# A change to a kernel

A Trainium2 kernel in raw Bass. Each change is traced through the code before it is run; then its result is given, and at the end why.

## The inputs

From the reference program:

~~~python
D_MODEL = 1024
BATCH = 1
SEQ = 256
DEPTH = 1
PLE_DIM = 256
D_CONF = D_MODEL // 2
D_SC = D_MODEL // 2
N_GROUPS_CONF = 8
N_GROUPS_SC = 8
CONF_KERNEL = 31
SC_KERNEL = 3
FFN_KERNEL = 3
D_FF = 2816
EPS = 1e-6
W_IN_COLS = 2 * D_CONF + 3 * D_SC + 2 * D_MODEL
HEAD_DIM = 64
SWA_Q_HEADS = 8
SWA_KV_HEADS = 2
SWA_GROUP = SWA_Q_HEADS // SWA_KV_HEADS
WINDOW = 128
DIFF_HEADS = 4
DIFF_V_DIM = 2 * HEAD_DIM
SWA_WIDTH = SWA_Q_HEADS * HEAD_DIM
DIFF_WIDTH = DIFF_HEADS * DIFF_V_DIM
MIX_WIDTH = SWA_WIDTH + DIFF_WIDTH
QA_COLS = SWA_Q_HEADS * HEAD_DIM
KA_COLS = SWA_KV_HEADS * HEAD_DIM
VA_COLS = SWA_KV_HEADS * HEAD_DIM
QB_COLS = DIFF_HEADS * 2 * HEAD_DIM
KB_COLS = DIFF_HEADS * 2 * HEAD_DIM
VB_COLS = DIFF_HEADS * DIFF_V_DIM
IN_COLS = QA_COLS + KA_COLS + VA_COLS + QB_COLS + KB_COLS + VB_COLS
Q_BLOCK = 128
D_FF_2 = 4 * D_MODEL
CONV_WIDTH = 3
_drawn_inputs = setup_inputs
def setup_inputs(seed=0):
    out = dict(first_inputs(seed))
    for name, value in second_inputs(seed + 1).items():
        if name != "x":
            out[name + "_2"] = value
    return out
def setup_inputs(seed=0):
    import zlib
    import numpy as np
    out = dict(_drawn_inputs(seed))
    spreads = {}
    factors = {'b_gate': 8.0,
     'ln_a_b': 4.768,
     'conv_f_b': 4.076,
     'g_ple': 5.335,
     'diff_lq1_2': 6.161,
     'diff_lk1_2': 5.218,
     'conv_b_2': 3.421,
     'diff_lq2_2': 64.0,
     'diff_lk2_2': 64.0}
    for name, (base, spread) in spreads.items():
        noise = np.random.default_rng([zlib.crc32(name.encode()), seed]).standard_normal(out[name].shape)
        drawn = base * np.exp(spread * noise) if base else spread * noise
        out[name] = __import__('jax').numpy.asarray(drawn.astype(out[name].dtype))
    for name, factor in factors.items():
        out[name] = (out[name] * factor).astype(out[name].dtype)
    return out
~~~

## The kernel

This version passes the check below. Parts that the changes do not touch are left out, as marked.

~~~python
import math
from contextlib import ExitStack
import numpy as np
import concourse.bass as bass
from concourse import mybir
P = 128
TOK = 256
D = 1024
DC = D // P
D_CONF = D_SC = 512
CK = D_CONF // P
TAPS_A, TAPS_B, TAPS_F = 31, 3, 3
# ... lines 13 to 33 left out
RING = 4
SQ_RING = 6
LEAD = 3
# ... lines 37 to 89 left out
for _step in STEPS:
    _tiles = [IN2_TILES[_step["unit"]]] if _step["unit"] is not None else []
    _y_tiles = [("y", _c) for _c in _step["y_chunks"][:1] if _c < LATE_Y]
    _v_tiles = [("v_T", _step["v_trans"])] if _step["v_trans"] is not None else []
# ... lines 94 to 97 left out
CHUNK0 = {}
_n = 0
for _name, _chunks in [("h_in", DC), ("s", CK), ("a", CK), ("mix", DC), ("f", FC), ("y", DC), ("f2", FC2)]:
    CHUNK0[_name] = _n
    _n += _chunks
# ... lines 103 to 108 stand in the diff
SQ, ADD = {}, {}
for _name in NORMS:
    for _c in range(CK if _name == "ln" else DC):
        for _key in [("final", _c), ("final_g", _c)] if _name == "final" else [(_name, _c)]:
            SQ[_key] = len(SQ) + 1
            if _name != "up2" and 0 < _c < (CK if _name == "ln" else DC) - (_name not in ALL_ADDED):
                ADD[_key] = len(ADD) + 1
SQ_SRC0 = {"up": 0, "gate": DC, "final": 2 * DC, "up2": 3 * DC}
SCALES = {"in": 1, "up": 2, "gate": 3, "final": 4, "up2": 5}
SCALED0 = {"in": 0, "up": IN_DEFERRED, "gate": IN_DEFERRED + 2 * FC,
           "up2": IN_DEFERRED + 2 * FC + DC}
TAP0 = {"up": 0, "up2": FC}
# ... lines 121 to 130 stand in the diff
    if u < UNIT0["b_out"]:
        return 4 <= u and (u % 2 == 1 or u % RING == 0 and u > IN_DEFERRED)
    if u < UNIT0["up"]:
        return u % 2 == 1 and u not in (UNIT0["ple"] + 1, UNIT0["ple"] + 3)
    if UNIT0["gate"] + LEAD <= u < UNIT0["in2"] or u == UNIT0["down"] + LEAD:
        return False
    return u % RING == 3 and u != UNIT0["up"] + LEAD
VEC_COLS = [("g_mix", DC), ("b_gate", 2 * DC), ("conv_a_w", CK * TAPS_A), ("conv_a_b", CK),
            ("ln_a_g", CK), ("ln_a_b", CK), ("conv_b_w", CK * TAPS_B), ("g_ffn", DC),
# ... lines 140 to 157 left out
MAPS = [("swa", h, 0) for h in SWA_ORDER] + [("diff", h, m) for h in range(4) for m in range(2)]
# ... lines 159 to 183 left out
        r[t] = ("src_ready", CHUNK0["y"] + tile[1] + (2 if tile[1] < 4 else 1)) if tile[0] == "y" else \
# ... lines 185 to 187 left out
def build(nc, d):
# ... lines 189 to 191 left out
    with ExitStack() as ctx:
# ... lines 193 to 228 left out
        h_hi = sb("h_hi", [P, DC, TOK], f32r)
# ... lines 230 to 244 left out
        last_sq = sb("last_sq", [P, 2, TOK])
        scales = sb("scales", [P, 2, TOK])
        ev = [sb(f"ev{i}", [P, TOK]) for i in range(4)]
# ... lines 248 to 266 left out
        cv_pad = place("cv_pad", [P, CK, TOK + TAPS_B - 1])
# ... lines 268 to 285 left out
        row_sum = place("row_sum", [P, 16, 2])
        rden = place("rden", [P, 16, 2])
        y_ss = place("y_ss", [P, 5, 2])
        y_ms, y_rstd = place("y_ms", [P, 5, 2]), place("y_rstd", [P, 5, 2])
# ... lines 290 to 295 stand in the diff
            if c >= LATE_Y:
                return late_y[(c - LATE_Y) % 2][:, 0:TOK]
            half = c % 2 if c < 4 else 0
            return bank[IN2_TILE["y", c - half] % RING][:, half * TOK:(half + 1) * TOK]
        def vcol(name, i):
# ... lines 301 to 308 stand in the diff
            return slice(HALF * half, HALF * half + HALF)
        def block_cols(m):
            if m < N_SWA:
                return ((0, P + 1), (PIECE, 3 * PIECE - 2))
# ... lines 313 to 318 left out
        vec_in, const_in, p_in = sem("vec_in"), sem("const_in"), sem("p_in")
        raw_in = [sem(f"raw_in{i}") for i in range(RING)]
        hi_ready = sem("hi_ready")
        lo_ready = [sem(f"lo_ready{i}") for i in range(RING)]
        unit_done = sem("unit_done")
        src_ready = sem("src_ready")
        op_hi, op_lo = sem("op_hi"), sem("op_lo")
        p_hi_ready, p_lo_ready = sem("p_hi_ready"), sem("p_lo_ready")
        sq_src = sem("sq_src")
        sq_ready = sem("sq_ready")
# ... lines 329 to 331 left out
        ms_ready = sem("ms_ready")
        ms_step = sem("ms_step")
        pow_step = sem("pow_step")
        scales_ready = sem("scales_ready")
# ... lines 336 to 338 left out
        scaled = sem("scaled")
        gg_ready = sem("gg_ready")
        rstd_ready = sem("rstd_ready")
# ... lines 342 to 345 left out
        sig_ready = sem("sig_ready")
        pad_ready = sem("pad_ready")
# ... lines 348 to 357 left out
        taps_done = sem("taps_done")
        gelu_ready = sem("gelu_ready")
        res_step = sem("res_step")
        pg_ready = sem("pg_ready")
        copied = sem("copied")
# ... lines 363 to 383 left out
        def slot(u):
            return u % RING
# ... lines 386 to 397 left out
        def _(sp):
            def load(name, i, wait, col=0):
                s, n = wait
                if n is not None:
                    sp.wait_ge(lo_ready[s], n)
# ... lines 403 to 417 left out
            sp.dma_start(vec[:], d["vec"]).then_inc(vec_in, 16)
# ... lines 419 to 422 left out
            for name, units, _ in PHASES:
# ... lines 424 to 435 left out
                if name == "gate":
                    sp.wait_ge(unit_done, UNIT0["gate"])
                    sp.dma_start(dist[:], d["dist"].rearrange("p (c t) -> p c t", c=2)
                                 ).then_inc(dist_in, 16)
                if name == "up2":
                    sp.wait_ge(unit_done, UNIT0["up2"])
                    sp.dma_start(post_gain[:], d["post_gain"].partition_broadcast(P)
                                 ).then_inc(post_gain_in, 16)
            for n in range(4):
                b, half = divmod(n, 2)
                sp.wait_ge(out_ready, n + 1)
                sp.dma_start(d["out"].rearrange("p (b n) -> p b n", b=2)[:, b, o_cols(half)],
                             X_tok[:, b, o_cols(half)]).then_inc(stored, 16)
            sp.wait_ge(stored, 16 * 4)
        @block.gpsimd
        def _(pool):
            nc.gpsimd.memset(minus_half[:], -0.5).then_inc(pool_const, 1)
            pool.wait_ge(pool_const, 1)
            def rest_of_unit(u, it=0, blocks=None):
                if u < N_UNITS and on_pool(u):
# ... lines 456 to 458 left out
                    nc.gpsimd.tensor_tensor(w_lo[s][:, cols], raw[s][:, cols],
                                            w_hi[s][:, cols].bitcast(f32), ALU.subtract
                                            ).then_inc(lo_ready[s], 1)
            def add_square(name, c):
# ... lines 463 to 465 left out
                pool.wait_ge(sq_ready, SQ[name, c])
# ... lines 467 to 471 left out
            def power(name):
                pool.wait_ge(ms_ready, NORM[name] + 1)
                nc.gpsimd.tensor_tensor(rstd[:, 0:2], mean_sq[:, 0:2], minus_half[:, 0:2], ALU.pow
                                        ).then_inc(rstd_ready, 1)
            def fill_pads():
                pool.wait_ge(unit_done, UNIT0["gate"])
# ... lines 478 to 480 left out
                for col in (P, 2 * PIECE - 2):
                    nc.gpsimd.tensor_copy(
                        score[:, 0:N_SWA, col].rearrange("p (j g) -> p j g", g=2),
# ... lines 484 to 489 stand in the diff
                    pool.wait_ge(p_hi_ready, c + 1)
                    nc.gpsimd.tensor_tensor(p_lo[:, c, :], p_raw[:, c, :],
                                            p_hi[:, c, :].bitcast(f32), ALU.subtract
# ... lines 493 to 495 left out
            rest_of_unit(UNIT0["b_out"] - 1 + LEAD)
            rest_of_unit(UNIT0["b_out"] + LEAD)
            power("ln")
            for u in range(UNIT0["b_out"] + 1, UNIT0["o"]):
                rest_of_unit(u + LEAD)
            for c in range(DC):
                rest_of_unit(UNIT0["o"] + c + LEAD)
                add_square("up", c)
            for j in range(RING):
                rest_of_unit(UNIT0["up"] + j + LEAD)
# ... lines 506 to 529 left out
            pool.wait_ge(ms_ready, NORM["final"] + 1)
# ... lines 531 to 533 left out
            nc.gpsimd.tensor_tensor(rstd_in2[:], rstd[:, 0:2], rstd[:, 2:4], ALU.mult
                                    ).then_inc(rstd_ready, 1)
            for n, step in enumerate(STEPS):
# ... lines 537 to 543 left out
                if 3 <= n < 3 + DC:
                    c = n - 3
                    if c == 0:
                        pool.wait_ge(h_lo_ready, DEFERRED0["in2"] + DC)
                        pool.wait_ge(scales_ready, SCALES["final"])
                        pool.wait_ge(vec_in, 16)
                    nc.gpsimd.tensor_scalar(X[:, c, :], X[:, c, :], vcol("g_final", c), None,
                                            ALU.mult).then_inc(x_final, 1)
# ... lines 552 to 561 left out
            pool.wait_ge(sq_src, SQ_SRC0["up2"] + 1)
            for c in range(1, DC):
                pool.wait_ge(res_step, DC + c + 1)
                nc.gpsimd.tensor_tensor(X[:, c, :], tmp[c % 4][:], X[:, c, :], ALU.add
                                        ).then_inc(sq_src, 1)
# ... lines 567 to 581 left out
        def _(act):
            def round_unit(u, it=0, blocks=None):
# ... lines 584 to 586 left out
                if on_side(u):
                    act.wait_ge(unit_done, UNIT0["out2"])
                elif u >= RING:
                    act.wait_ge(unit_done, RING * it + (u - RING + 1))
                nc.scalar.activation(hi_of(u)[:, cols], raw[s][:, cols], ACT.Copy).then_inc(hi_ready, 1)
            def ahead(u):
                if u + LEAD < N_UNITS:
                    round_unit(u + LEAD)
            def square(name, c, source, scale=1.0):
# ... lines 596 to 611 left out
                nc.scalar.activation(to, source, ACT.Square, scale=scale).then_inc(sq_ready, 1)
            def gained(name, c, gain):
                nc.scalar.activation((h2_hi if name in ("in", "in2") else h_hi)[:, c, :],
                                     X[:, c, :], ACT.Copy, scale=gain).then_inc(h_hi_ready, 1)
            def gained_and_squared(norm, name, c, gain):
                act.wait_ge(sq_src, SQ_SRC0[norm] + c + 1)
                gained(name, c, gain)
                square(norm, c, X[:, c, :])
            def keep_scales(name, parts=1):
                act.wait_ge(rbc_ready, NORM[name] + 1)
                nc.scalar.activation(scales[:, 0:parts, :].rearrange("p s t -> p (s t)"),
                                     rbc[:, 0:parts * TOK], ACT.Copy).then_inc(scales_ready, 1)
            def round_chunk(n, hi):
                act.wait_ge(src_ready, n + 1)
                nc.scalar.activation(hi, src[n % 2][:], ACT.Copy).then_inc(op_hi, 1)
# ... lines 627 to 633 stand in the diff
                act.wait_ge(x_in[c // 2], 16)
                gained("in", c, g_first[:, c:c + 1])
            for u in (1, 2):
                round_unit(u)
            for n in range(DC // 2):
                to = sumsq[:].rearrange("p s t -> p (s t)") if n == 0 else sq_pair[n - 1][:]
                nc.scalar.activation(to, X[:, 2 * n:2 * n + 2, :].rearrange("p c t -> p (c t)"),
# ... lines 641 to 657 stand in the diff
            act.wait_ge(p_in, 16)
            for c in range(2):
                nc.scalar.activation(p_hi[:, c, :], p_raw[:, c, :], ACT.Copy
                                     ).then_inc(p_hi_ready, 1)
            for i in range(CK):
                for r in range(3):
                    u = 8 + 3 * i + r
                    ahead(u)
                    if r == 0 and i > 0:
                        round_s(i - 1)
# ... lines 668 to 674 stand in the diff
                u = 20 + n
                ahead(u)
                if n == 0:
                    round_s(CK - 1)
                if u == LN_MEAN + 1:
                    for c in range(CK):
                        act.wait_ge(ln_step, c + 1)
# ... lines 682 to 688 stand in the diff
                nc.scalar.activation(branch[:, 2 * i:2 * i + 2, :].rearrange("p c t -> p (c t)"),
                                     bank[slot(TILE0["ple"] + i)][:], ACT.Copy
                                     ).then_inc(branch_ready, 1)
            def silu_sigmoid(c):
                act.wait_ge(ln_step, CK + c + 1)
                nc.scalar.activation(ev[c][:], conv[:, c, :], ACT.Sigmoid,
                                     bias=vcol("ln_a_b", c), scale=vcol("ln_a_g", c)
                                     ).then_inc(silu_ready, 1)
            def round_a(c):
                round_chunk(CHUNK0["a"] + c, a_hi[:, c, :])
# ... lines 699 to 713 left out
            for i in range(4):
                ahead(UNIT0["a_out"] + i)
                act.wait_ge(src_ready, CHUNK0["mix"] + 2 * i + 2)
                nc.scalar.activation(h2_hi[:, 2 * i:2 * i + 2, :].rearrange("p c t -> p (c t)"),
                                     bank[slot(TILE0["a_out"] + i)][:], ACT.Copy).then_inc(op_hi, 2)
# ... lines 719 to 721 left out
            def round_hidden(n0, j, q):
                act.wait_ge(src_ready, j + (n0 + 1))
                nc.scalar.activation(f_hi[:, ds(j, 1), :], src[q][:], ACT.Copy).then_inc(op_hi, 1)
            def gelu(name, j, q, per_pair):
                act.wait_ge(taps_done, 2 * per_pair * j + (TAPS_DONE0[name] + 2))
                nc.scalar.activation(ev[q][:], cg[q][:], ACT.Gelu_apprx_tanh).then_inc(gelu_ready, 1)
            def feed_forward(name, it, value_conv, w, b, first=False, last_blocks=None):
                base, t0, n0 = UNIT0[name], TILE0[name], FF_CHUNK0[name]
                per_pair = 2 if value_conv else 1
                for n in range(RING):
# ... lines 732 to 742 left out
                    if r == 0 or value_conv:
                        act.wait_ge(scaled, RING * it + (SCALED0[name] + n + 1))
# ... lines 745 to 770 left out
            for c in range(DC):
# ... lines 772 to 778 left out
                act.wait_ge(scaled, SCALED0["gate"] + c + 1)
                tile = bank[slot(TILE0["gate"] + c)][:, 0:TOK]
                nc.scalar.activation(tile, tile, ACT.Sigmoid).then_inc(pg_ready, 1)
# ... lines 782 to 787 left out
            def copy_v(i):
# ... lines 789 to 791 left out
                nc.scalar.activation(to, bank[slot(IN2_TILE["v_T", i])][:, 0:TOK].rearrange(
                    "p (b n) -> p b n", b=2), ACT.Copy).then_inc(v_ready, 1)
# ... lines 794 to 805 left out
            def y_squares(i):
                act.wait_ge(y_done, 2 * (8 if i == 0 else 8 + 2 * i))
                for b in range(2):
                    part = y_a[:, b, :] if i == 0 else y_b[:, b, P * (i - 1):P * i]
# ... lines 810 to 836 left out
            def keep_branch(name, norm, c, unit, gain):
                act.wait_ge(unit_done, unit + 1)
# ... lines 839 to 860 left out
            def o_squares(half, b):
                if b == 0:
                    act.wait_ge(half_done, half + 1)
                else:
                    act.wait_ge(unit_done, UNIT0["down2"] + 16 * (half + 1))
                if half or b:
                    act.wait_ge(o_ss_done, 2 * half + b)
                nc.scalar.activation(o_sq[:], o_tile(half, b)[:], ACT.Square, scale=D ** -0.5,
                                     accum_out=o_ss[:, b, half:half + 1]).then_inc(o_ss_done, 1)
# ... lines 870 to 880 left out
        def _(dve):
            def rest_of_unit(u, it=0, blocks=None):
# ... lines 883 to 887 left out
                nc.vector.tensor_tensor(lo_of(u)[:, cols], raw[s][:, cols],
                                        hi_of(u)[:, cols].bitcast(f32), ALU.subtract
                                        ).then_inc(lo_ready[s], 1)
            def ahead(u):
                if u + LEAD < N_UNITS:
                    rest_of_unit(u + LEAD)
            def gained_rest(name, c, gain):
                hi, lo = (h2_hi, h2_lo) if name in ("in", "in2") else (h_hi, h_lo)
# ... lines 896 to 899 left out
            def add_squares(name):
                for c in range(1, DC - 1):
                    n = ADD[name, c]
                    dve.wait_ge(sq_ready, SQ[name, c])
# ... lines 904 to 907 left out
            def mean_square(name):
                dve.wait_ge(stat_ready, NORM[name] + 1)
                first = nc.vector.tensor_scalar(mean_sq[:, 0:2], stat[:, 0:2], EPS, None, ALU.add)
                if name != "final":
                    first.then_inc(ms_ready, 1)
# ... lines 913 to 915 left out
                nc.vector.reciprocal(inv_ms[:], mean_sq[:, 0:2]).then_inc(ms_step, 1)
                dve.wait_ge(ms_step, 2)
                nc.vector.tensor_tensor(mean_sq[:, 2:4], stat[:, 2:4], inv_ms[:], ALU.mult
                                        ).then_inc(ms_step, 1)
# ... lines 920 to 925 stand in the diff
                    dve.wait_ge(scales_ready, SCALES[name])
                tile = bank[slot(t)][:, 0:TOK]
                nc.vector.tensor_tensor(tile, tile, scales[:, 0, :], ALU.mult).then_inc(scaled, 1)
            def src_free(n):
                if n >= 2:
                    dve.wait_ge(op_lo, n - 1)
            def rest_of_chunk(n, hi, lo):
                dve.wait_ge(op_hi, n + 1)
                nc.vector.tensor_tensor(lo, src[n % 2][:], hi.bitcast(f32), ALU.subtract
# ... lines 935 to 938 left out
            for i in (0, 1):
                nc.vector.memset(a_pad[i][:, 0:TAPS_A - 1], 0.0).then_inc(memset_done, 1)
            nc.vector.memset(cv_pad[:, :, 0:TAPS_B - 1], 0.0).then_inc(memset_done, 1)
# ... lines 942 to 947 left out
            for n in range(1, DC // 2):
                dve.wait_ge(sq_ready, 2 * n + 2)
# ... lines 950 to 953 left out
            def conv_steps(first, last):
                for n in range(first, min(last, 2 * TAPS_A)):
                    pair, k = divmod(n, TAPS_A)
                    tap = TAPS_A - 1 if k == 0 else k - 1
                    for r in range(2):
                        i = 2 * pair + r
                        w = vcol("conv_a_w", i * TAPS_A + tap)
                        if k == 0:
                            dve.wait_ge(pad_ready, i + 1)
                            nc.vector.tensor_scalar(conv[:, i, :], a_pad[i][:, tap:tap + TOK],
                                                    w, vcol("conv_a_b", i), ALU.mult, ALU.add
                                                    ).then_inc(conv_step, 1)
                        else:
                            dve.wait_ge(conv_step, 2 * n + r - 1)
                            nc.vector.scalar_tensor_tensor(conv[:, i, :], a_pad[i][:, tap:tap + TOK],
                                                           w, conv[:, i, :], ALU.mult, ALU.add
                                                           ).then_inc(conv_step, 1)
            def conv_beside(u):
                first = sum(CONV_STEPS[:u])
# ... lines 973 to 1007 stand in the diff
                                        ALU.subtract).then_inc(op_lo, 1)
            for i in range(CK):
                for r in range(3):
                    u = 8 + 3 * i + r
                    ahead(u)
# ... lines 1013 to 1019 stand in the diff
                        dve.wait_ge(unit_done, u + 1)
                        nc.vector.tensor_tensor(s_tile(i), s_tile(i), sconv[:, i % 2, :], ALU.mult
                                                ).then_inc(src_ready, 1)
                    conv_beside(u)
# ... lines 1024 to 1030 stand in the diff
                                                ).then_inc(sconv_step, 1)
                        for tap in (0, 1):
                            dve.wait_ge(sconv_step, 3 * i + 1 + tap)
                            nc.vector.scalar_tensor_tensor(sc if tap == 0 else sconv[:, i % 2, :],
                                                           cv_pad[:, i, tap:tap + TOK],
                                                           vcol("conv_b_w", 3 * i + tap), sc,
                                                           ALU.mult, ALU.add).then_inc(sconv_step, 1)
            for n in range(2 * DC):
                ahead(20 + n)
                conv_beside(20 + n)
                if n == 0:
                    rest_s(CK - 1)
            def gate_branch(i):
                dve.wait_ge(unit_done, UNIT0["b_out"] + i + 1)
# ... lines 1045 to 1062 left out
            def affine(c):
                dve.wait_ge(ln_step, CK + c + 1)
                nc.vector.tensor_scalar(tmp[c][:], conv[:, c, :], vcol("ln_a_g", c),
                                        vcol("ln_a_b", c), ALU.mult, ALU.add).then_inc(affine_done, 1)
            def silu_chunk(c):
# ... lines 1068 to 1071 left out
                nc.vector.tensor_tensor(src[n % 2][:], tmp[c][:], ev[c][:], ALU.mult
                                        ).then_inc(src_ready, 1)
# ... lines 1074 to 1107 left out
            def gated(i):
                dve.wait_ge(unit_done, UNIT0["a_out"] + i + 1)
                dve.wait_ge(gates_ready, 2 * DC)
                tile = bank[slot(TILE0["a_out"] + i)][:]
                nc.vector.tensor_tensor(tile, tile, pair_of(gate_a, i), ALU.mult).then_inc(mix_step, 1)
            def mixed(i):
                dve.wait_ge(mix_step, 4 + i + 1)
                tile = bank[slot(TILE0["a_out"] + i)][:]
                nc.vector.tensor_tensor(tile, tile, pair_of(mix, i), ALU.add).then_inc(src_ready, 2)
            def rest_mixed(i):
                dve.wait_ge(op_hi, CHUNK0["mix"] + 2 * i + 2)
# ... lines 1119 to 1129 left out
            def add_to_x(name, c, source, wait):
                dve.wait_ge(*wait)
                nc.vector.tensor_tensor(X[:, c, :], source, X[:, c, :], ALU.add
                                        ).then_inc(sq_src, 1)
# ... lines 1134 to 1147 left out
            def tap(name, k, tile, c, source, col, w):
                if k == 1:
                    dve.wait_ge(tap_ready, tile + (TAP0[name] + 1))
                else:
                    dve.wait_ge(taps_done, 2 * tile + (TAPS_DONE0[name] + 1))
                nc.vector.scalar_tensor_tensor(c[:, k:TOK], source[:, 0:TOK - k],
                                               vcol(w, 3 * col + (2 - k)), c[:, k:TOK],
                                               ALU.mult, ALU.add).then_inc(taps_done, 1)
            def value_tap(name, k, j, q, w):
                tap(name, k, 2 * j + 1, cv[q], bank[slot(TILE0[name] + 2 * q + 1)], 2 * j + 1, w)
            def multiply(name, j, q, value_conv):
                if value_conv:
                    dve.wait_ge(taps_done, 4 * j + (TAPS_DONE0[name] + 4))
                    value = cv[q][:]
                else:
                    dve.wait_ge(scaled, 2 * j + (SCALED0[name] + 2))
# ... lines 1164 to 1166 left out
                nc.vector.tensor_tensor(src[q][:], value, ev[q][:], ALU.mult
                                        ).then_inc(src_ready, 1)
# ... lines 1169 to 1214 left out
            for c in range(DC + 1):
# ... lines 1216 to 1221 left out
                if c > 0:
                    tile = bank[slot(TILE0["gate"] + c - 1)][:, 0:TOK]
                    dve.wait_ge(pg_ready, c)
# ... lines 1225 to 1233 left out
            def copy_out(tile, unit):
                kind, i = tile
                source = bank[slot(IN2_TILE[tile])]
                dve.wait_ge(unit_done, UNIT0["in2"] + unit + 1)
                dve.wait_ge(scales_ready, SCALES["final"])
# ... lines 1239 to 1244 left out
                nc.vector.scalar_tensor_tensor(to, source[:, 0:TOK], scale, scales[:, 0, :],
                                               ALU.mult, ALU.mult).then_inc(copied, 1)
            def biased_max(m):
# ... lines 1248 to 1255 left out
                nc.vector.scalar_tensor_tensor(
# ... lines 1257 to 1259 left out
                    ALU.mult, ALU.add).then_inc(bias_done, 1)
# ... lines 1261 to 1264 left out
            def denominators(m):
                kind, h, part = MAPS[m]
# ... lines 1267 to 1272 left out
                nc.vector.tensor_scalar(rden[:, m, :], rden[:, m, :], neg_lam[:, 0:1], None,
                                        ALU.mult).then_inc(den_done, 1)
            def scaled_output(m):
                kind, h, part = MAPS[m]
# ... lines 1277 to 1293 left out
            def y_mean_square(i):
                dve.wait_ge(y_ss_done, 2 * (i + 1))
                nc.vector.tensor_scalar(y_ms[:, i, :], y_ss[:, i, :], 1.0 / (512 if i == 0 else P),
                                        EPS, ALU.mult, ALU.add).then_inc(y_ms_done, 1)
# ... lines 1298 to 1303 left out
            def y_gained(c):
# ... lines 1305 to 1308 left out
                if c < 4:
                    nc.vector.tensor_scalar(src[n % 2][:], source, vcol("swa_out_g_2", c), None,
                                            ALU.mult).then_inc(src_ready, 1)
                else:
                    nc.vector.tensor_scalar(src[n % 2][:], source, vcol("diff_subln_g_2", 0),
                                            1.0 - LAMBDA_INIT, ALU.mult, ALU.mult
                                            ).then_inc(src_ready, 1)
# ... lines 1316 to 1362 left out
            for c in range(DC):
                if c >= 4:
                    dve.wait_ge(sq_src, SQ_SRC0["up2"] + c - 3)
# ... lines 1366 to 1375 left out
            for n in range(1, DC // 2):
                dve.wait_ge(sq_ready, SQ["up2", 2 * n + 1])
# ... lines 1378 to 1383 left out
            def with_gain(half, b):
                dve.wait_ge(o_ss_done, 2 * half + b + 1)
                nc.vector.tensor_tensor(o_gain[:, b, o_cols(half)], o_tile(half, b)[:],
                                        post_gain[:, o_cols(half)], ALU.mult).then_inc(o_gained, 1)
# ... lines 1388 to 1391 left out
            def add_result(b, half):
                dve.wait_ge(o_gained, 2 * half + b + 1)
                nc.vector.scalar_tensor_tensor(X_tok[:, b, o_cols(half)], o_gain[:, b, o_cols(half)],
                                               o_rstd[:, b:b + 1], X_tok[:, b, o_cols(half)],
                                               ALU.mult, ALU.add).then_inc(out_ready, 1)
            for r in range(32):
# ... lines 1398 to 1405 left out
                if r == 2:
                    rest_of_hidden(CHUNK0["f2"], FC2 - 1, 1)
# ... lines 1408 to 1417 left out
            o_mean_square(1)
            with_gain(1, 1)
            dve.wait_ge(o_rstd_done, 2)
            add_result(1, 0)
# ... lines 1422 to 1428 stand in the diff
            def bank_free(t, it=0, per_it=0):
                if t >= RING:
                    name, n = RELEASE[t - RING]
                    pe.wait_ge(sems[name], per_it * it + n)
            def unit_here(u, it=0):
                pe.wait_ge(lo_ready[slot(u)], it + (u // RING + 1))
            def products(ps, s, block0, ks, hi, lo, start, stop, ready=None, w=None):
                w_of = w or (w_hi[s], w_lo[s])
                for n, k in enumerate(ks):
                    if ready is not None:
                        pe.wait_ge(*ready(k))
                    b = block0 + n
                    wh, wl = (part[:, b * P:(b + 1) * P] for part in w_of)
                    nc.tensor.matmul(ps, wh, hi[:, k, :], start=start and n == 0, stop=False)
                    nc.tensor.matmul(ps, wh, lo[:, k, :], start=False, stop=False)
                    last = nc.tensor.matmul(ps, wl, hi[:, k, :], start=False,
                                            stop=stop and n == len(ks) - 1)
                return last
            def lagging(tiles, ks, hi, lo, hi_here, lo_here, start, stop):
                for k in list(ks) + [None]:
# ... lines 1449 to 1454 left out
                    if k != ks[0]:
                        behind = ks[-1] if k is None else k - 1
                        pe.wait_ge(*lo_here(behind))
                        for ps, s in tiles:
# ... lines 1459 to 1461 left out
                            if stop and k is None:
                                last.then_inc(unit_done, 1)
            def chunk_rounded(name):
                return lambda k: (op_hi, CHUNK0[name] + k + 1)
            def deferred_rounded(name):
                return lambda k: (h_hi_ready, DEFERRED0[name] + k + 1)
            def chunk_ready(name):
                return lambda k: (op_lo, CHUNK0[name] + k + 1)
            def deferred_ready(name):
                return lambda k: (h_lo_ready, DEFERRED0[name] + k + 1)
            def mean_squares(name):
                col = ones_over[:, 0:1] if name == "ln" else ones_over[:, P:P + 1]
                parts = ["final", "final_g"] if name == "final" else [name]
                chunks = CK if name == "ln" else DC
                sums = (sumsq,) if name in ALL_ADDED else (sumsq, last_sq)
                if name == "in":
                    sums = (sumsq[:, 0:1, :], sumsq[:, 1:2, :])
                    pe.wait_ge(sum_ready, ADD["in", DC - 2])
                elif name == "up2":
                    sums = (sumsq[:, 0:1, :], sumsq[:, 1:2, :])
# ... lines 1482 to 1492 stand in the diff
                last.then_inc(stat_ready, 1)
            def broadcast_rsqrt(name):
                pe.wait_ge(rstd_ready, NORM[name] + 1)
                for n, values in enumerate([rstd_in2, rstd] if name == "final" else [rstd]):
# ... lines 1497 to 1501 left out
            def plain_units(name, count, hi, lo, ready=None, norm=None, start=0):
                for i in range(start, count):
                    u, t = UNIT0[name] + i, TILE0[name] + i
                    unit_here(u)
                    bank_free(t)
                    products(bank[slot(t)][:, 0:TOK], slot(u), 0, range(DC), hi, lo, True, True,
                             ready if i == 0 else None).then_inc(unit_done, 1)
# ... lines 1509 to 1512 left out
            def first_pair(name, hi, lo, rounded, ready, norm=None, late=2):
                u, t = UNIT0[name], TILE0[name]
                tiles = [(bank[slot(t + n)][:, 0:TOK], slot(u + n)) for n in range(2)]
                for n, (ps, s) in enumerate(tiles):
                    unit_here(u + n)
                    bank_free(t + n)
                    products(ps, s, 0, range(DC - late), hi, lo, True, False,
                             ready if n == 0 else None)
                lagging(tiles, range(DC - late, DC), hi, lo, rounded, ready, False, True)
                if norm:
                    mean_squares(norm)
            def keep_warm(count, to):
                for _ in range(count):
# ... lines 1526 to 1533 stand in the diff
                    nc.tensor.matmul(ps, wh, h2_lo[:, k, :], start=False, stop=False)
                unit_here(u)
                for k in range(DC):
                    last = nc.tensor.matmul(ps, w_lo[slot(u)][:, k * P:(k + 1) * P], h2_hi[:, k, :],
                                            start=False, stop=k == DC - 1)
                last.then_inc(unit_done, 1)
# ... lines 1540 to 1546 stand in the diff
                hi, lo = (h2_hi, h2_lo) if early else (h_hi, h_lo)
                first = 0
                if u == 1:
                    pe.wait_ge(hi_ready, u + 1)
                    rounded_first(u)
# ... lines 1552 to 1565 stand in the diff
                    unit_here(24 + n, it)
                    bank_free(24 + n, it, RING)
                    products(bank[slot(24 + n)][:, 0:TOK], slot(24 + n), 0, range(DC), h_hi, h_lo,
                             True, True).then_inc(unit_done, 1)
            for u in range(IN_STATIC, UNIT0["b_out"]):
                unit_here(u)
                bank_free(u)
                products(bank[slot(u)][:, 0:TOK], slot(u), 0, range(DC), h_hi, h_lo, True, True
                         ).then_inc(unit_done, 1)
                if u == LN_MEAN:
                    for c in range(CK):
                        if c == 0:
                            pe.wait_ge(conv_step, 4 * TAPS_A)
# ... lines 1579 to 1581 left out
            def paired_units(name, i, k, hi, lo, ready):
# ... lines 1583 to 1589 left out
                last.then_inc(unit_done, 1)
# ... lines 1591 to 1602 left out
            def up_units(name, it):
                per_it = {"up": (4, 2), "up2": (8, 8)}[name]
                for n in range(RING):
# ... lines 1606 to 1608 left out
                    products(bank[slot(t)][:, 0:TOK], slot(u), 0, range(DC), h_hi, h_lo, True, True
                             ).then_inc(unit_done, 1)
            first_pair("up", h_hi, h_lo, deferred_rounded("up"), deferred_ready("up"), norm="up")
            for n in (2, 3):
# ... lines 1613 to 1615 left out
                products(bank[slot(t)][:, 0:TOK], slot(u), 0, range(DC), h_hi, h_lo, True, True
                         ).then_inc(unit_done, 1)
# ... lines 1618 to 1621 left out
            def down_tile(name, i, t, it, per_tile, ready=None):
                k = BLOCKS[name]
                for r in range(per_tile):
# ... lines 1625 to 1631 left out
                    products(bank[slot(t)][:, 0:TOK], slot(u), 0, range(k * r, k * r + k),
                             f_hi, f_lo, r == 0, r == per_tile - 1, ready).then_inc(unit_done, 1)
# ... lines 1634 to 1636 left out
            def project(u):
# ... lines 1638 to 1646 left out
                products(bank[slot(t)][:, 0:TOK], slot(UNIT0["in2"] + u), first, range(first, DC),
                         h2_hi, h2_lo, first == 0, True).then_inc(unit_done, 1)
            def transpose_v(i):
                t = IN2_TILE["v_T", i]
                bank_free(t)
                pe.wait_ge(copied, COPIED[V_TILES[i]])
# ... lines 1653 to 1656 left out
            def score_part(m, b):
                kind, h, part = MAPS[m]
# ... lines 1659 to 1667 left out
            def score_pair(m):
                kind, h, _ = MAPS[m]
                pe.wait_ge(copied, COPIED["q_a", h % 4] if kind == "swa" else COPIED["q_b", h])
# ... lines 1671 to 1701 left out
            def y_transposes(c):
# ... lines 1703 to 1708 left out
                else:
                    pe.wait_ge(src_ready, CHUNK0["y"] + c - 1)
# ... lines 1711 to 1715 left out
            def out2_part(i, first, end):
# ... lines 1717 to 1727 left out
                if end == DC:
                    last.then_inc(unit_done, 1)
            for n, step in enumerate(STEPS):
                if n >= len(IN2_TILES) and step["out2"] is not None:
                    i, chunks = step["out2"]
# ... lines 1733 to 1780 left out
            last.then_inc(unit_done, 1)
            pe.wait_ge(sq_src, SQ_SRC0["up2"] + DC)
            for b in range(2):
                if b == 1:
                    pe.wait_ge(scales_ready, SCALES["up2"])
# ... lines 1786 to 1798 left out
            for half in range(2):
# ... lines 1800 to 1802 left out
                for r in range(by_unit):
# ... lines 1804 to 1814 left out
                    last.then_inc(unit_done, 1)
            for b in range(2):
                for r in range(FC2 // 2 - RING, FC2 // 2):
# ... lines 1818 to 1823 left out
                    if b == 1:
                        last.then_inc(unit_done, 1)
# ... lines 1826 to 1834 left out
def kernel(**inputs):
# ... lines 1836 to 1850 left out
    parts = {"q_a": q_a, "k_a": w2[:, 512:640], "v_a": w2[:, 640:768], "q_b": w2[:, 768:1280],
# ... lines 1852 to 1891 left out
~~~

## The check

Each version is built for the chip and then run in the instruction-level simulator with its race detector on. The run must end, and the outputs must be finite and agree with the reference within bounds. A version can fail by a data race, a semaphore race, a deadlock, NaN or inf, wrong values, a read of memory that it has not written, or a refusal by the build. The simulator fills memory that was never written with NaN and refuses most reads of bytes that still belong to an earlier tile.

## Change 1, to the kernel above

~~~diff
--- before.py
+++ after.py
@@ -103,6 +103,10 @@
 DEFERRED0 = {"in": 0, "up": DC, "gate": 2 * DC, "in2": 3 * DC, "up2": 4 * DC}
 IN_DEFERRED = 8
 IN_STATIC, LN_MEAN = 32, 34
+IN_VALUES = (0, 2, 4)
+IN_BANKS = {1: 0, 3: 1, 5: 2, 6: 3, 7: 1}
+IN_FREE = {4: ("ms_ready", 1), 7: ("sig_ready", 2), 8: ("sig_ready", 1), 9: ("sig_ready", 4),
+           10: ("sig_ready", 3), 11: ("pad_ready", 4)}
 NORMS = ["in", "ln", "up", "gate", "final", "post", "up2"]
 NORM = {name: i for i, name in enumerate(NORMS)}
 ALL_ADDED = ("up", "gate")
@@ -121,10 +125,9 @@
 TAPS_DONE0 = {"up": 0, "up2": 2 * FC}
 GELU0 = {"up": 0, "up2": FC}
 FF_CHUNK0 = {"up": CHUNK0["f"], "up2": CHUNK0["f2"]}
-CONV_STEPS = [{6: 1, 7: 3}.get(u, 0) if u < 8 else (2, 1, 2)[(u - 8) % 3] if u < 20 else
-              (3, 3, 3, 2)[u % 4] if u < LN_MEAN else 0 for u in range(36)]
+CONV_STEPS = [0 if u < 8 else (2, 1, 2)[(u - 8) % 3] if u < 20 else 3 if u < LN_MEAN else 0
+              for u in range(36)]
 assert sum(CONV_STEPS[:LN_MEAN]) >= 2 * TAPS_A
-IN_CHUNKS = [[], [0], [1, 2], [3, 4], [5, 6], [7], [], []]
 def on_pool(u):
     if UNIT0["in2"] <= u < UNIT0["up2"] + LEAD:
         return False
@@ -290,6 +293,7 @@
         bank = [ctx.enter_context(nc.psum_tensor(f"bank{i}", [P, 512], f32)) for i in range(8)]
         stat, rbc = bank[4], bank[5]
         a_pad = [bank[6], bank[7], bank[4], bank[5]]
+        a_value = [pad[:, TAPS_A - 1:TAPS_A - 1 + TOK] for pad in a_pad]
         late_y = [bank[6], bank[7]]
         score_ps, probT_ps, pv_ps = [bank[6], bank[7]], bank[4], bank[5]
         def y_tile(c):
@@ -301,8 +305,12 @@
             return vec[:, ds(COL[name] + i, 1)]
         X_tok = branch[:].rearrange("p c t -> p (c t)").rearrange("p (b n) -> p b n", b=2)
         xT_ps = [[bank[6], bank[7]], [bank[4], bank[5]]]
+        def in_tile(u):
+            if u < IN_DEFERRED:
+                return a_value[IN_VALUES.index(u)] if u in IN_VALUES else bank[IN_BANKS[u]][:, 0:TOK]
+            return bank[slot(u)][:, 0:TOK]
         def s_tile(i):
-            return bank[slot(10 + 3 * i)][:, 0:TOK]
+            return in_tile(10 + 3 * i)
         def o_tile(half, b):
             return bank[slot(TILE0["down2"] + 2 * half + b)]
         def o_cols(half):
@@ -484,6 +492,8 @@
                         sinks[:].rearrange("p (g j) -> p j g", g=2)).then_inc(pads_done, 1)
             power("in")
             for u in range(1, UNIT0["b_out"] - 1):
+                if u + LEAD in (5, 7, 9):
+                    pool.wait_ge(lo_ready[slot(u + LEAD - 1)], (u + LEAD - 1) // RING + 1)
                 rest_of_unit(u + LEAD)
                 if u in (24, 26):
                     c = u // 2 - 12
@@ -627,7 +637,7 @@
             def load_table(function):
                 nc.scalar.activation(unused, zeros, function)
             act.wait_ge(memset_done, 1)
-            load_table(ACT.Copy)
+            load_table(ACT.Sigmoid)
             round_unit(0)
             act.wait_ge(g_first_in, 16)
             for c in range(DC):
@@ -641,17 +651,29 @@
                                      ACT.Square).then_inc(sq_ready, 2)
             for u in range(3):
                 ahead(u)
-            load_table(ACT.Sigmoid)
             keep_scales("in")
-            for u in range(IN_DEFERRED):
-                if u >= 3:
-                    ahead(u)
-                if u % 2:
-                    act.wait_ge(scaled, u + 1)
-                    nc.scalar.activation(ev[u // 2][:], bank[slot(u)][:, 0:TOK], ACT.Sigmoid
-                                         ).then_inc(sig_ready, 1)
-                for c in IN_CHUNKS[u]:
-                    round_chunk(CHUNK0["h_in"] + c, h_hi[:, c, :])
+            def gate_sigmoid(i):
+                act.wait_ge(scaled, 2 * i + 2)
+                nc.scalar.activation(ev[i][:], in_tile(2 * i + 1), ACT.Sigmoid).then_inc(sig_ready, 1)
+            def round_in(c):
+                round_chunk(CHUNK0["h_in"] + c, h_hi[:, c, :])
+            ahead(3)
+            gate_sigmoid(0)
+            round_in(0)
+            round_in(1)
+            ahead(4)
+            ahead(5)
+            gate_sigmoid(1)
+            round_in(2)
+            round_in(3)
+            round_in(4)
+            round_in(5)
+            ahead(6)
+            ahead(7)
+            round_in(6)
+            round_in(7)
+            gate_sigmoid(2)
+            gate_sigmoid(3)
             def round_s(i):
                 act.wait_ge(src_ready, CHUNK0["s"] + i + 1)
                 nc.scalar.activation(s_hi[:, i, :], s_tile(i), ACT.Copy).then_inc(op_hi, 1)
@@ -668,7 +690,7 @@
                     if r == 0:
                         act.wait_ge(unit_done, u + 1)
                         act.wait_ge(pad_ready, i + 1)
-                        nc.scalar.activation(ev[i][:], bank[slot(u)][:, 0:TOK], ACT.Copy
+                        nc.scalar.activation(ev[i][:], in_tile(u), ACT.Copy
                                              ).then_inc(sig_ready, 1)
             act.wait_ge(vec_in, 16)
             for n in range(2 * DC):
@@ -682,7 +704,7 @@
                         square("ln", c, conv[:, c, :])
                 act.wait_ge(unit_done, u + 1)
                 g, c, b = (gate_b, n, DC + n) if n < DC else (gate_a, n - DC, n - DC)
-                nc.scalar.activation(g[:, c, :], bank[slot(u)][:, 0:TOK], ACT.Sigmoid,
+                nc.scalar.activation(g[:, c, :], in_tile(u), ACT.Sigmoid,
                                      bias=vcol("b_gate", b)).then_inc(gates_ready, 1)
             def keep_embedding(i):
                 act.wait_ge(unit_done, UNIT0["ple"] + i + 1)
@@ -920,6 +942,12 @@
                 dve.wait_ge(ms_step, 3)
                 nc.vector.tensor_scalar(mean_sq[:, 2:4], mean_sq[:, 2:4], EPS, None, ALU.add
                                         ).then_inc(ms_ready, 1)
+            def scale_in(u):
+                dve.wait_ge(unit_done, u + 1)
+                if u == 0:
+                    dve.wait_ge(scales_ready, SCALES["in"])
+                nc.vector.tensor_tensor(in_tile(u), in_tile(u), scales[:, 0, :], ALU.mult
+                                        ).then_inc(scaled, 1)
             def scale_tile(name, n, t, u, it=0):
                 dve.wait_ge(unit_done, RING * it + (u + 1))
                 if isinstance(it, int) and n == 0:
@@ -973,35 +1001,47 @@
                 conv_steps(first, first + CONV_STEPS[u])
             ahead(0)
             mean_square("in")
-            for u in (1, 2):
-                ahead(u)
-            for u in range(IN_DEFERRED):
-                if u >= 3:
-                    ahead(u)
-                scale_tile("in", u, u, u)
-                for c in IN_CHUNKS[u]:
+            dve.wait_ge(rstd_ready, 1)
+            ahead(1)
+            def in_sources(first):
+                for c in (first, first + 1):
                     n = CHUNK0["h_in"] + c
                     src_free(n)
                     nc.vector.scalar_tensor_tensor(src[n % 2][:], X[:, c, :], g_first[:, c:c + 1],
                                                    rbc[:, 0:TOK], ALU.mult, ALU.mult
                                                    ).then_inc(src_ready, 1)
-                    if c == DC - 1:
-                        dve.wait_ge(src_ready, n + 1)
-                        for i in (2, 3):
-                            nc.vector.memset(a_pad[i][:, 0:TAPS_A - 1], 0.0).then_inc(memset_done, 1)
-                if u % 2:
-                    i = u // 2
-                    dve.wait_ge(sig_ready, i + 1)
-                    if i >= 2:
-                        dve.wait_ge(memset_done, 8)
-                    nc.vector.tensor_tensor(a_pad[i][:, TAPS_A - 1:TAPS_A - 1 + TOK],
-                                            bank[slot(u - 1)][:, 0:TOK], ev[i][:], ALU.mult
-                                            ).then_inc(pad_ready, 1)
-                for c in IN_CHUNKS[u]:
+            def in_rests(first):
+                for c in (first, first + 1):
                     rest_of_chunk(CHUNK0["h_in"] + c, h_hi[:, c, :], h_lo[:, c, :])
-                if u == 5:
-                    dve.wait_ge(vec_in, 16)
-                conv_beside(u)
+            def pad_a(i):
+                dve.wait_ge(sig_ready, i + 1)
+                nc.vector.tensor_tensor(a_value[i], in_tile(2 * i), ev[i][:], ALU.mult
+                                        ).then_inc(pad_ready, 1)
+            scale_in(0)
+            scale_in(1)
+            in_sources(0)
+            pad_a(0)
+            in_rests(0)
+            ahead(3)
+            scale_in(2)
+            scale_in(3)
+            in_sources(2)
+            pad_a(1)
+            in_rests(2)
+            in_sources(4)
+            in_rests(4)
+            ahead(5)
+            in_sources(6)
+            dve.wait_ge(src_ready, CHUNK0["h_in"] + DC)
+            for i in (2, 3):
+                nc.vector.memset(a_pad[i][:, 0:TAPS_A - 1], 0.0).then_inc(memset_done, 1)
+            in_rests(6)
+            for i in (2, 3):
+                scale_in(2 * i)
+                scale_in(2 * i + 1)
+                pad_a(i)
+            ahead(7)
+            dve.wait_ge(vec_in, 16)
             def rest_s(i):
                 dve.wait_ge(op_hi, CHUNK0["s"] + i + 1)
                 nc.vector.tensor_tensor(s_lo[:, i, :], s_tile(i), s_hi[:, i, :].bitcast(f32),
@@ -1013,7 +1053,7 @@
                     if r == 1:
                         dve.wait_ge(sig_ready, CK + i + 1)
                         dve.wait_ge(unit_done, u + 1)
-                        nc.vector.tensor_tensor(cv_pad[:, i, TAPS_B - 1:], bank[slot(u)][:, 0:TOK],
+                        nc.vector.tensor_tensor(cv_pad[:, i, TAPS_B - 1:], in_tile(u),
                                                 ev[i][:], ALU.mult).then_inc(pad_ready, 1)
                     if r == 2:
                         dve.wait_ge(sconv_step, 3 * i + 3)
@@ -1024,7 +1064,7 @@
                     if r == 0 and i > 0:
                         rest_s(i - 1)
                     if r == 1:
-                        sc = bank[slot(u)][:, 0:TOK]
+                        sc = in_tile(u)
                         dve.wait_ge(pad_ready, CK + i + 1)
                         nc.vector.tensor_scalar(sc, cv_pad[:, i, 2:2 + TOK],
                                                 vcol("conv_b_w", 3 * i + 2), None, ALU.mult
@@ -1422,7 +1462,7 @@
             add_result(1, 1)
         sems = dict(pad_ready=pad_ready, sig_ready=sig_ready, src_ready=src_ready,
                     mix_step=mix_step, branch_ready=branch_ready, gates_ready=gates_ready,
-                    sq_src=sq_src, pg_ready=pg_ready, taps_done=taps_done, copied=copied,
+                    ms_ready=ms_ready, sq_src=sq_src, pg_ready=pg_ready, taps_done=taps_done, copied=copied,
                     v_ready=v_ready, sconv_step=sconv_step, op_lo=op_lo)
         @block.tensor
         def _(pe):
@@ -1482,11 +1522,11 @@
                     pe.wait_ge(pair_sum, DC // 2 - 1)
                 else:
                     pe.wait_ge(sum_ready, ADD[parts[-1], chunks - len(sums)])
-                if name not in ALL_ADDED + ("up2", "in"):
-                    pe.wait_ge(sq_ready, SQ[parts[-1], chunks - 1])
                 for n in range(len(parts)):
                     for b in range(2):
                         for k, part in enumerate(sums):
+                            if part is last_sq and b == 0:
+                                pe.wait_ge(sq_ready, SQ[parts[n], chunks - 1])
                             last = nc.tensor.matmul(stat[:, 2 * n + b:2 * n + b + 1],
                                                     part[:, n, b * P:(b + 1) * P], col,
                                                     start=k == 0, stop=k == len(sums) - 1)
@@ -1526,8 +1566,9 @@
                     nc.tensor.matmul(to, ones_over[:, 0:P], ones_over[:, 0:P], start=True, stop=True)
             pe.wait_ge(memset_done, 2)
             keep_warm(WARM_UP, rbc[:, 0:P])
+            pe.wait_ge(memset_done, 5)
             def rounded_first(u):
-                ps = bank[slot(u)][:, 0:TOK]
+                ps = in_tile(u)
                 for k in range(DC):
                     wh = w_hi[slot(u)][:, k * P:(k + 1) * P]
                     nc.tensor.matmul(ps, wh, h2_hi[:, k, :], start=k == 0, stop=False)
@@ -1540,7 +1581,11 @@
             for u in range(24):
                 if u != 1:
                     unit_here(u)
-                bank_free(u)
+                if u in IN_FREE:
+                    name, n = IN_FREE[u]
+                    pe.wait_ge(sems[name], n)
+                elif u >= 12:
+                    bank_free(u)
                 early = u < IN_DEFERRED
                 ready = deferred_ready("in") if u == 0 else \
                     chunk_ready("h_in") if u == IN_DEFERRED else None
@@ -1552,14 +1597,14 @@
                     continue
                 if u in (2, 3):
                     first = DC - 2 if u == 2 else DC // 2
-                    products(bank[slot(u)][:, 0:TOK], slot(u), 0, range(first), hi, lo, True, False)
+                    products(in_tile(u), slot(u), 0, range(first), hi, lo, True, False)
                     if u == 2:
                         pe.wait_ge(memset_done, 3)
                         mean_squares("in")
                     else:
                         pe.wait_ge(ident_in, 16)
                         broadcast_rsqrt("in")
-                products(bank[slot(u)][:, 0:TOK], slot(u), first, range(first, DC), hi, lo,
+                products(in_tile(u), slot(u), first, range(first, DC), hi, lo,
                          first == 0, True, ready).then_inc(unit_done, 1)
             with pe.Fori(0, 2, 1) as it:
                 for n in range(RING):
~~~

### Trace

1. Hunks in order.
- Constants: `IN_VALUES`, `IN_BANKS`, `IN_FREE`; `CONV_STEPS` zero below unit 8; `IN_CHUNKS` removed.
- `a_value`, `in_tile`: units 0, 2, 4 go to banks 6, 7, 4, columns 30:286; units 1, 3, 5, 6, 7 to banks 0, 1, 2, 3, 1.
- Pool: new `lo_ready` waits before units 5, 7, 9.
- ACT: table load moved; sigmoids, `ahead`, `round_in` reordered; `in_tile` renames.
- DVE: `scale_in`, `in_sources`, `in_rests`, `pad_a`; `wait_ge(rstd_ready, 1)`; `ahead(2)`, `ahead(4)`, `ahead(6)` gone; the wait `memset_done, 8` gone.
- `sems` gains `ms_ready`.
- PE: the `sq_ready` wait moves into the `mean_squares` loop; new `memset_done, 5`; `IN_FREE` replaces `bank_free` below 12.

2. Dropped `ahead` calls. Units 5, 7, 9 satisfy `4 <= u and u % 2 == 1`, so Pool subtracts them; 11 also. Unit 8 has `8 > IN_DEFERRED` false, so it stays on DVE. DVE keeps `ahead(0), (1), (3), (5), (7)`: units 3, 4, 6, 8, 10. Nothing is lost, provided the guard in DVE's `rest_of_unit` skips Pool units; that guard is left out.

3. Conv counts. Units 8 to 19: 5 × 4 = 20. Units 20 to 33: 14 × 3 = 42. Total 62 = `2 * TAPS_A`, so the assert holds and `conv_step` reaches 124 = `4 * TAPS_A` at unit 33. Pair 1 starts at step 31, in unit 23, long after `pad_ready` 4. Closed.

4. `memset_done`. The old DVE wait for 8 follows two pad memsets, so 6 increments come earlier. `cv_pad` is the last printed, the two `a_pad` memsets precede it. Values 4, 5, 6 fit three earlier memsets (ACT waits 1, PE waits 2 and 3). PE's wait for 5 then orders unit 0 and unit 2 (banks 6, 7, `start=True`) behind both memsets. The PSUM page of the Trainium skill states that a first matmul clears bits, not data, so columns 0:30 keep their zeros.

5. Unit 4 into bank 4 (`stat`). `IN_FREE[4] = ("ms_ready", 1)`: DVE has read `stat[:, 0:2]`. Unit 4 writes columns 30:286. DVE later memsets `a_pad[2][:, 0:30]` in the same bank. Is unit 4's matmul stream finished by then? Chain: the memset follows `in_sources(6)`, whose `src_free(7)` waits `op_lo` 6, from `in_rests(4)`, which waits `op_hi` 6, from ACT's `round_in(5)`. Before that ACT ran `ahead(5)` = `round_unit(8)`, with `act.wait_ge(unit_done, u - RING + 1)` = 5. Unit 4 is complete. The collision does not arise.

6. Memset of `a_pad[3]` = bank 5 = `rbc`. Readers: `keep_scales` on ACT (ordered by `scales_ready` in `scale_in(0)`) and `in_sources`; `dve.wait_ge(src_ready, CHUNK0["h_in"] + DC)` = 8 covers all eight reads. Closed.

7. Deadlock check of the new orders.
- DVE `ahead(1)` (unit 4) needs ACT `round_unit(4)`, waiting `unit_done` 1: met. `rstd_ready` 1 comes from Pool's `power("in")`, its first work after `ms_ready` 1.
- PE unit 3: `broadcast_rsqrt`, then `unit_done` 4. ACT: `keep_scales`, `ahead(3)` (unit 6, `unit_done` 3), sigmoid 0 (`scaled` 2).
- Pool unit 5 waits `lo_ready[0]` ≥ 2 (unit 4): met. Unit 7 waits `lo_ready[2]` ≥ 2 (unit 6, DVE `ahead(3)` after `in_rests(0)`): met. Unit 9 waits `lo_ready[0]` ≥ 3 (unit 8, DVE `ahead(5)`).
- ACT `round_unit(8)` needs `unit_done` 5: PE unit 4 needs only `lo_ready[0]` 2 and `ms_ready` 1. It stands before sigmoid 1, which DVE's `pad_a(1)` awaits; no cycle.
- ACT `ahead(6)`, `ahead(7)` need `unit_done` 6 and 7: units 5 and 6 have no bank wait, their banks 2 and 3 being fresh. Then `round_in(6)`, `(7)`.
- Unit 7 waits `sig_ready` 2: met. DVE `scale_in(7)` waits `unit_done` 8.
All waits can be met.

8. Bank reuse. Unit 7 in bank 1 after sigmoid 1 read unit 3's tile (`sig_ready` 2). Unit 8 in bank 0 after `sig_ready` 1. Unit 9 in bank 1 after `sig_ready` 4 (sigmoid of unit 7). Unit 10 in bank 2 after `sig_ready` 3. Unit 11 in bank 3 after `pad_ready` 4 (`pad_a(3)` read unit 6). Each matches its last reader.

9. `pad_a` operands. `pad_a(0)` reads `in_tile(0)` = `a_value[0]` (PSUM) and `ev[0]` (SBUF): one PSUM input, in place, fp32 at byte 120. Legal. Read after `scale_in(0)`: `sig_ready` 1 follows `scaled` 2, which both scalings increment in DVE order. For `pad_a(2)`: `scaled` 6; for `pad_a(3)`: `scaled` 8, covering `scale_in(6)`. Closed.

10. The removed `dve.wait_ge(memset_done, 8)`. Same-engine neighbours: memset of bank 4 columns 0:30, then `scale_in(4)` on columns 30:286, disjoint bytes on one engine. The conv reads of columns 0:30 for pads 2 and 3 stand behind the waits for `pad_ready` 3 and 4 and for `conv_step`, with no `memset_done` wait. Is the memset's completion known? `pad_a(2)` waits `sig_ready` 3, behind `scaled` 6, incremented by DVE instructions issued after the memsets; `in_rests(6)` and four more DVE ops lie between. The old waits for pads 0 and 1 had no explicit memset wait printed either, but here the point rests on the DVE queue being strict FIFO, as the PSUM page states, with later increments observed. `pad_a(3)` writes bank 5 columns 30:286 over `rbc`, after the `src_ready` 8 wait. Likely closed; a residual risk.

11. `in_sources(0)` reads `rbc`: ordered by `scales_ready` 1, which follows `rbc_ready` and ACT's read of bank 5. `src_free(2)` waits `op_lo` 1, from `in_rests(0)`. `round_in` waits `src_ready` c+1. Values unchanged.

12. `mean_squares` wait. The old wait applied to "ln", "final", "post". New: inside the loop, for `part is last_sq and b == 0`, `SQ[parts[n], chunks - 1]`. For "ln": k = 0 reads `sumsq` behind `sum_ready`; k = 1 waits for the last square. For "final": n = 0 waits `SQ["final", 7]`, n = 1 `SQ["final_g", 7]`, each for its own half of `last_sq`. The new hazard: the first matmul into `stat` (bank 4) now issues before the last square. For "ln", bank 4 is `a_pad[2]`; `sum_ready` follows squares, which follow `ln_step`, after the conv finished. For "final", `sum_ready` at `ADD["final_g", 6]` follows squares behind `sq_src`; the previous `stat` reader, `mean_square("gate")`, is long done. "post" handling is left out. No printed access conflicts.

13. ACT table: Copy and Square are filler functions; the dummy activation only changes function, still behind `memset_done` 1. `vec_in` is waited before the first `conv_beside(8)`. `ev[i]` reuse at units 8+ keeps `pad_ready` i+1.

14. Weighing. No certain fault appears. The riskiest new access is the memset into bank 4 beside unit 4's matmuls, closed by ACT's `unit_done` 5 wait in `round_unit(8)` through `op_hi` and `op_lo`. Next is the dropped `memset_done` 8 wait, which could show as a data race. The forecast is a pass.

Verdict before the run: it passes the check (chance of passing: 70 in 100).

### Result

The version passed the check. It also gave the right result on a Trainium2 chip.

## Why change 1 passed

A near version failed with a data race:

~~~text
PsumBankConflict: PSUM bank conflict (core 0): DVE READ(bank0) and the earlier PE WRITE(bank0) both use PSUM bank 0, partitions 0-31, and nothing orders them: the earlier instruction is PE instruction #129 and engine DVE is only synchronized with PE instructions through #106.
Prior Instruction I-3990 :  PE Matmult out=[dt.float32@bank0_set+256:[[512, 128], [1, 256]]] in=[dt.float32r@h2_lo_83_set+768:[[2048, 128], [1, 256]], dt.float32r@w_hi0_70_set+384:[[1408, 128], [1, 128]]] start_tensor_calc=False stop_tensor_calc=False tile_size=(128, 128) tile_position=(0, 0) 
[cut]
~~~

From that version to this one (the hunks that bear on the fault; 5 others are left out):

~~~diff
--- before.py
+++ after.py
@@ -103,5 +103,9 @@
 DEFERRED0 = {"in": 0, "up": DC, "gate": 2 * DC, "in2": 3 * DC, "up2": 4 * DC}
 IN_DEFERRED = 8
-IN_HALVES, IN_STATIC, LN_MEAN = 24, 32, 34
+IN_STATIC, LN_MEAN = 32, 34
+IN_VALUES = (0, 2, 4)
+IN_BANKS = {1: 0, 3: 1, 5: 2, 6: 3, 7: 1}
+IN_FREE = {4: ("ms_ready", 1), 7: ("sig_ready", 2), 8: ("sig_ready", 1), 9: ("sig_ready", 4),
+           10: ("sig_ready", 3), 11: ("pad_ready", 4)}
 NORMS = ["in", "ln", "up", "gate", "final", "post", "up2"]
 NORM = {name: i for i, name in enumerate(NORMS)}
@@ -302,6 +307,7 @@
         xT_ps = [[bank[6], bank[7]], [bank[4], bank[5]]]
         def in_tile(u):
-            half = u // RING % 2 if u < IN_HALVES else 0
-            return bank[slot(u)][:, half * TOK:(half + 1) * TOK]
+            if u < IN_DEFERRED:
+                return a_value[IN_VALUES.index(u)] if u in IN_VALUES else bank[IN_BANKS[u]][:, 0:TOK]
+            return bank[slot(u)][:, 0:TOK]
         def s_tile(i):
             return in_tile(10 + 3 * i)
@@ -1577,6 +1582,9 @@
                 if u != 1:
                     unit_here(u)
-                if u >= 2 * RING:
-                    bank_free(u - RING)
+                if u in IN_FREE:
+                    name, n = IN_FREE[u]
+                    pe.wait_ge(sems[name], n)
+                elif u >= 12:
+                    bank_free(u)
                 early = u < IN_DEFERRED
                 ready = deferred_ready("in") if u == 0 else \
~~~

The change most easily breaks where a unit's matmuls write a PSUM bank that ScalarE or VectorE still uses. The rule comes from the PSUM page of the Trainium skill: two engines collide on one bank and quadrant even at disjoint columns, so the guard goes by bank.

The near version set `half = u // RING % 2`, which put unit 4 in columns 256:512 of bank 0, and its `if u >= 2 * RING` gave units below 8 no bank wait. The message shows `PE Matmult out=...bank0_set+256` fed from `h2_lo` and `w_hi0`. An early unit with slot 0 in the second half is unit 4. The unordered DVE read is likely `scale_in(0)` or `pad_a(0)` on unit 0's half of the same bank.

This version gives units 0 to 6 seven different banks: 6, 0, 7, 1, 4, 2, 3. Every reuse up to unit 11 waits for the last reader through `IN_FREE`. Unit 4 enters `stat`'s bank after `ms_ready` 1, unit 7 after `sig_ready` 2, units 8 to 10 after `sig_ready` 1, 4 and 3, and unit 11 after `pad_ready` 4. `pe.wait_ge(memset_done, 5)` keeps units 0 and 2 behind the memsets of banks 6 and 7, by the counts that step 4 inferred. The later memset in bank 4 follows `unit_done` 5, through `round_unit(8)`, `op_hi` 6 and `op_lo` 6.

The trace in hindsight. Steps 5 and 8 decided it: each reused bank was matched to its last reader and the wait on it.

Step 10 miscounts in "`in_rests(6)` and four more DVE ops lie between": between the memsets and `pad_a(2)` stand the two ops of `in_rests(6)` and two more, `scale_in(4)` and `scale_in(5)`.

Step 2 rested on the left-out guard in DVE's `rest_of_unit`. Step 4 inferred the values 4, 5, 6 of `memset_done` from unprinted memsets. Step 12 rested on left-out waits in `square` and `add_square`.

The pass, with the race detector on, settles step 10's doubt about the dropped `memset_done, 8` wait for the checker. It also bears out steps 2 and 4. The chip run gave the right result.

To carry over. When matmul output tiles are moved among PSUM banks, list every tile that shares a bank, disjoint columns included, and check that each matmul group waits on an increment made after the last ScalarE or VectorE access to that bank.
